# A change to a kernel

A Trainium2 kernel in Tile. Each change is traced through the code before it is run; then its result is given, and at the end why.

## The inputs

From the reference program:

~~~python
D_MODEL = 1024
BATCH = 1
SEQ = 512
DEPTH = 2
NUM_MIXERS = 4
RMS_EPS = 1e-6
ROPE_THETA = 500000.0
ATTN_BLOCK = 128
SSM_D_INNER = 2 * D_MODEL
SSM_HEAD_DIM = 64
SSM_N_HEADS = SSM_D_INNER // SSM_HEAD_DIM
SSM_D_STATE = 128
SSM_N_GROUPS = 8
SSM_CONV = 4
SSM_CHUNK = 128
SSM_BC_DIM = SSM_N_GROUPS * SSM_D_STATE
SSM_CONV_DIM = SSM_D_INNER + 2 * SSM_BC_DIM
SSM_IN_COLS = SSM_D_INNER + SSM_CONV_DIM + SSM_N_HEADS
SSM_DT_MIN = 0.001
SSM_DT_MAX = 0.1
MLA_N_HEADS = 16
MLA_Q_LORA = 3 * D_MODEL // 8
MLA_KV_LORA = D_MODEL // 4
MLA_NOPE_DIM = 128
MLA_ROPE_DIM = 64
MLA_V_DIM = 128
MLA_QK_DIM = MLA_NOPE_DIM + MLA_ROPE_DIM
MLA_WIDTH = MLA_N_HEADS * MLA_V_DIM
MLA_IN_COLS = MLA_Q_LORA + MLA_KV_LORA + MLA_ROPE_DIM + MLA_WIDTH
FOX_N_HEADS = 16
FOX_HEAD_DIM = 128
FOX_WIDTH = FOX_N_HEADS * FOX_HEAD_DIM
FOX_IN_COLS = 3 * FOX_WIDTH + FOX_N_HEADS + FOX_WIDTH
FOX_F_BIAS_MEAN = 3.0
DIL_CONFIGS = ((128, 1), (512, 4), (2048, 16))
DIL_N_HEADS = 8
~~~

The reference program's inputs, by name, type and shape:

~~~text
x: float32 [1, 512, 1024]
norm_w: float32 [2, 1024]
final_norm_w: float32 [1024]
ssm_in_w: float32 [1, 1024, 6176]
ssm_conv_w: float32 [1, 4, 4096]
ssm_conv_b: float32 [1, 4096]
ssm_dt_bias: float32 [1, 32]
ssm_A_log: float32 [1, 32]
ssm_D: float32 [1, 32]
ssm_norm_w: float32 [1, 2048]
ssm_out_w: float32 [1, 2048, 1024]
mla_in_w: float32 [1, 1024, 2752]
mla_q_norm_w: float32 [1, 384]
mla_kv_norm_w: float32 [1, 256]
mla_uq_w: float32 [1, 384, 3072]
mla_ukv_w: float32 [1, 256, 4096]
mla_out_w: float32 [1, 2048, 1024]
fox_in_w: float32 [0, 1024, 8208]
fox_f_bias: float32 [0, 16]
fox_out_w: float32 [0, 2048, 1024]
dil_in_w: float32 [0, 1024, 10240]
dil_out_w: float32 [0, 1024, 1024]
~~~

## The kernel

This version passes the check below. Parts that the changes do not touch are left out, as marked.

~~~python
import functools
import itertools
from contextlib import ExitStack
import numpy as np
import concourse.bass as bass
import concourse.tile as tile
from concourse import mybir
F32 = mybir.dt.float32
F32R = mybir.dt.float32r
AF = mybir.ActivationFunctionType
ALU = mybir.AluOpType
P = 128
T = 512
D = 1024
KD = D // P
NCH = T // P
EPS = 1e-6
NG = 8
NH = 32
MH = 16
QL, KVL = 384, 256
# ... lines 22 to 25 left out
K_N = 2048
U_IN, U_OUT0, U_M1, U_MZ, U_OUT1 = 0, 48, 64, 70, 86
S0P = (13.82, 14.2, 15.4, 15.6, 17.62)
SU = (0.64, 1.42)
P0 = (6.0, 6.8, 11.91, 15.25, 17.25, 24.88, 34.5)
P1 = (1.0, 2.4, 3.8, 12.0, 18.2)
# ... lines 32 to 46 stand in the diff
        self.st = net.st.pop(g)
        tri = lambda ap: ap.rearrange("p (c h) -> p c h", c=NCH)
        self.dt, self.dend, self.dtot = tri(net.dt[:]), tri(net.dend), tri(net.dtot)
        self.xw = self.wk.tile([P, 3, 4, 64], F32, tag="xw", name=net.nm("xw"), bufs=1)
        self.xdt = []
    def cb(self):
        nc, net, wk, v = self.nc, self.net, self.wk, self.nc.vector
        B, C = self.st["B"], self.st["C"]
        ch = lambda ap: ap.rearrange("p (c s) -> p c s", c=NCH)
        pb = net.ssd_aux()
        for c in range(3):
            s = slice(c * P, (c + 1) * P)
            nc.tensor.transpose(pb[:, s], B[:, s], net.ident)
        self.BT = wk.tile([P, 3 * P], F32, tag="BT", name=net.nm("BT"), bufs=1)
        nc.scalar.copy(self.BT[:], pb[:, :3 * P])
        pc = net.ssd_aux()
        for c in range(NCH):
# ... lines 64 to 66 left out
        v.tensor_tensor(ch(cb[:]), ch(pc[:]), net.triu[:, None, :].to_broadcast([P, NCH, P]), op=ALU.mult)
        for L in self.L:
            v.tensor_tensor(L[:], L[:], cb[:], op=ALU.mult)
    def x(self, j):
        nc, net, wk, v = self.nc, self.net, self.wk, self.nc.vector
        x = self.st[f"x{j}"]
        px = net.ssd_aux()
        for c in range(NCH):
# ... lines 75 to 77 left out
        xp = wk.tile([P, NCH, 2, 64], F32, tag="xdt", name=net.nm("xdt"), bufs=2)
        v.tensor_tensor(xp[:], px[:].rearrange("p (c h d) -> p c h d", c=NCH, h=2),
                        self.dt[:, :, h0:h0 + 2].unsqueeze(3).to_broadcast([P, NCH, 2, 64]), op=ALU.mult)
        v.tensor_tensor(self.xw[:, :, 2 * j:2 * j + 2, :], xp[:, :3],
                        self.dend[:, :3, h0:h0 + 2].unsqueeze(3).to_broadcast([P, 3, 2, 64]), op=ALU.mult)
        self.xdt.append(xp)
    def states(self):
        nc, net, wk, v = self.nc, self.net, self.wk, self.nc.vector
        ps = [net.ssd_aux(), net.ssd_aux()]
# ... lines 87 to 91 left out
        for c in range(3):
# ... lines 93 to 95 left out
            else:
                d = self.dtot[:, c, 4 * self.g:4 * self.g + 4].unsqueeze(2).to_broadcast([P, 4, 64])
                v.tensor_tensor(s[:], self.S[-1][:], d, op=ALU.mult)
                v.tensor_tensor(flat(s[:]), pp[c], flat(s[:]), op=ALU.add)
            self.S.append(s)
    def y(self):
        nc, net, wk, v, g = self.nc, self.net, self.wk, self.nc.vector, self.g
        C = self.st["C"]
        yds, yos, Es = [], [], []
        for j in range(2):
            E = wk.tile([P, T], F32, tag="E", name=net.nm("E"), bufs=2)
            h0 = 4 * g + 2 * j
            nc.sync.dma_start(E[:64, :], net.ea_d[h0:h0 + 1, :].to_broadcast([64, T]))
            nc.sync.dma_start(E[64:, :], net.ea_d[h0 + 1:h0 + 2, :].to_broadcast([64, T]))
            Es.append(E)
        for j in range(2):
            yo = net.ssd_aux()
            for c in range(1, NCH):
# ... lines 114 to 117 left out
        for j in range(2):
            yd = net.ps.tile([P, T], F32, tag="yd", name=net.nm("yd"), bufs=2)
            for c in range(NCH):
# ... lines 121 to 125 left out
        for j in range(2):
            E, yo, yd = Es[j], yos[j], yds[j]
            y = net.o16.tile([P, T], F32, tag="o", name=net.nm("y"))
            v.tensor_tensor(E[:, P:], yo[:, P:], E[:, P:], op=ALU.mult)
            d = net.cols[:, C_D + 2 * g + j:C_D + 2 * g + j + 1]
            v.scalar_tensor_tensor(y[:], self.st[f"x{j}"][:], d, yd[:], op0=ALU.mult, op1=ALU.add)
            v.tensor_tensor(y[:, P:], y[:, P:], E[:, P:], op=ALU.add)
            v.tensor_tensor(y[:], y[:], self.st[f"z{j}"][:], op=ALU.mult)
            self.ys.append(y)
class Net:
    def __init__(self, ctx, tc, t):
        self.ctx, self.tc, self.nc, self.t = ctx, tc, tc.nc, t
        self.n = 0
    def nm(self, s):
        self.n += 1
        return f"{s}_{self.n}"
    def build(self):
# ... lines 143 to 146 left out
        self.whi = pool("whi", 3)
        self.wlo = pool("wlo", 3)
        self.act = pool("act", 8)
        self.o16 = pool("o16", 16)
# ... lines 151 to 155 left out
        self.cols = const.tile([P, C_N], F32, name="cols")
        self.ident = const.tile([P, P], F32, name="ident")[:]
        self.rows = const.tile([P, 2 * NH], F32, name="rows")
        self.phase, self.group, self.before, self.head = "", [], [], None
        self.wqueue = nc.sync
        self.wq = []
# ... lines 162 to 167 stand in the diff
        for i in range(16):
            self.wq.append(("w", U_OUT0 + i))
        for i in range(6):
            self.wq.append(("w", U_M1 + i))
        self.wq += [("w", U_MZ + i) for i in range(3)] + [("ua", 0), ("w", U_MZ + 3), ("ub", 0), ("uc", 0), ("w", U_MZ + 4)]
        out = [("w", U_OUT1 + i) for i in range(16)]
        for h in range(14):
            j = h // 2 + 1
            self.wq += [("ua", j)] if h % 2 == 0 else [("ub", j), ("uc", j)]
            if h < 11:
                self.wq.append(("w", U_MZ + 5 + h))
            self.wq += [out.pop(0) for _ in range({11: 1, 12: 1, 13: 2}.get(h, 0))]
        self.wq += out
        with tc.tile_pool(name="ps_s", bufs=1, space=bass.MemoryType.PSUM) as ps, \
                tc.tile_pool(name="ssm", bufs=2) as wk:
            self.ps, self.wk = ps, wk
            self.ssm()
        with tc.tile_pool(name="ps_m", bufs=1, space=bass.MemoryType.PSUM, reuse_waits="tile") as ps, \
                tc.tile_pool(name="mla", bufs=2, reuse_waits="tile") as wk:
# ... lines 187 to 202 stand in the diff
        return i
    def S(self, out, in_, **k):
        if self.phase != "S":
            self.before = self.group
            self.phase, self.group = "S", []
        i = self.nc.scalar.activation(out, in_, AF.Silu, **k)
        self.link(i, self.before)
        self.group.append(i)
        return i
    def sched(self, feed, pieces=()):
        pieces = sorted(pieces, key=lambda p: p[0])
# ... lines 214 to 233 stand in the diff
        raw = self.wraw.tile([P, n], F32, tag="raw", name=self.nm("raw"))
        self.wqueue.dma_start(raw[:], self.t[kind][idx])
        return raw
    def split_weight(self, raw, cuts=()):
        nc = self.nc
        n = raw.shape[1]
        hi = self.whi.tile([P, n], F32R, tag="hi", name=self.nm("whi"))
# ... lines 241 to 247 stand in the diff
        return self.ps.tile([P, n], F32, tag="mm", name=self.nm("mm"), bufs=3)
    def passes(self, w, xh, xl, ks, base=0):
        hi, lo = w
        seq = []
        for k in range(ks):
            c = slice(base + k * P, base + (k + 1) * P)
            seq += [(hi[:, c], xh[k][:]), (hi[:, c], xl[k][:]), (lo[:, c], xh[k][:])]
        return seq
    def gemm(self, ps, w, xh, xl, ks, base=0):
        seq = self.passes(w, xh, xl, ks, base)
        for i, (a, b) in enumerate(seq):
            self.nc.tensor.matmul(ps, a, b, start=i == 0, stop=i == len(seq) - 1)
            if i % 6 == 5 and i < len(seq) - 1:
                yield 6 * 0.216
    def gemm2(self, ps, ws, xh, xl, ks):
        seqs = [self.passes(w, xh, xl, ks) for w in ws]
        for k in range(ks):
            for p, seq in zip(ps, seqs):
                for i in range(3 * k, 3 * k + 3):
                    self.nc.tensor.matmul(p, seq[i][0], seq[i][1], start=i == 0, stop=i == 3 * ks - 1)
# ... lines 268 to 274 stand in the diff
        lo = pool.tile([P, n], F32R, tag=tagp + "l", name=self.nm(tagp + "l"))
        nc.scalar.copy(hi[:], src)
        nc.vector.tensor_tensor(lo[:], src, hi[:].bitcast(F32), op=ALU.subtract)
        return hi, lo
    def rstd_of(self, pssum, n, pool=None, tags=("r0", "rt", "rr")):
# ... lines 280 to 283 left out
        self.E(r0[:], pssum, AF.Ln, scale=1.0 / n)
        self.E(r0[:], r0[:], AF.Exp, scale=-0.5)
        nc.vector.scalar_tensor_tensor(t[:], pssum, -0.5 / n, r0[:], op0=ALU.mult, op1=ALU.mult)
        nc.vector.tensor_tensor(t[:], t[:], r0[:], op=ALU.mult)
        nc.vector.scalar_tensor_tensor(r[:], t[:], 1.5, r0[:], op0=ALU.add, op1=ALU.mult)
        return r
    def eps_of(self, n):
        nc = self.nc
        if n not in self.epst:
            e = self.const.tile([P, 1], F32, name=f"eps{n}")
            nc.vector.memset(e[:], EPS * n / P)
# ... lines 295 to 297 left out
    def sumsq(self, tiles, n, pstag, pool=None, tags=("r0", "rt", "rr"), after=None):
        nc = self.nc
        acc = None
        for x in tiles:
# ... lines 302 to 305 left out
            if acc is None:
                acc = self.nrm.tile([P, T], F32, tag="sqa", name=self.nm("sqa"))
                nc.vector.tensor_scalar(acc[:], sq[:], self.eps_of(n), None, op0=ALU.add)
            else:
                nc.vector.tensor_tensor(acc[:], acc[:], sq[:], op=ALU.add)
        pool = pool or self.nrm
        hi = pool.tile([P, T], F32R, tag=tags[0], name=self.nm("sqh"))
        lo = pool.tile([P, T], F32R, tag=tags[1], name=self.nm("sql"))
        nc.scalar.copy(hi[:], acc[:])
        nc.vector.tensor_tensor(lo[:], acc[:], hi[:].bitcast(F32), op=ALU.subtract)
        ps = self.ps.tile([P, T], F32, tag=pstag, name=self.nm("pssq"), bufs=self.bufs[pstag])
        nc.tensor.matmul(ps[:], self.onesr[:], hi[:], start=True, stop=False)
        nc.tensor.matmul(ps[:], self.onesr[:], lo[:], start=False, stop=True)
        return ps[:]
    def ssm(self):
        tc, nc, t, wk = self.tc, self.nc, self.t, self.wk
        self.epst = {}
        self.st = {}
        self.bufs = {"aux": 3, "yd": 2, "mm": 3}
# ... lines 325 to 330 left out
        self.phase, self.group = "E", [self.head]
        raws = [self.wraw.tile([P, D], F32, tag="raw", name=self.nm("raw")) for _ in range(2)]
        self.wload = 2
        for k in range(KD):
# ... lines 335 to 337 left out
            if k % 2 == 0:
                s = slice(k * P, (k + 2) * P)
                for i, raw in enumerate(raws):
                    nc.sync.dma_start(raw[:, s], t["w"][i, :, s])
# ... lines 342 to 352 left out
        ws = [self.split_weight(raw, (256, 512, 768)) for raw in raws]
        for k in range(KD):
            a = self.o16.tile([P, T], F32R, tag="o", name=self.nm("vh"))
            b = self.o16.tile([P, T], F32R, tag="o", name=self.nm("vl"))
            last = nc.scalar.activation(a[:], self.xs[k][:], AF.Copy, scale=nw[:, k:k + 1])
            if k % 2 == 0:
                for w in ws:
                    next(w)
            nc.vector.scalar_tensor_tensor(b[:], self.xs[k][:], nw[:, k:k + 1], a[:].bitcast(F32), op0=ALU.mult,
                                           op1=ALU.subtract)
# ... lines 363 to 369 stand in the diff
        def norm0():
            pss = self.sumsq([x[:] for x in self.xs], D, "aux", after=last)
            box.append(self.rstd_of(pss, D))
        dt = self.ssm_dt(wdt, aux, vh, vl, lambda: box[0])
        step = lambda: next(dt, None)
        self.sched(self.ssm_in(0, None, None, (vh, vl, lambda: box[0] if box else None, 6)),
                   list(zip(S0P, (step, norm0, step, self.flush, step))))
        r = box[0]
        uh, ul = [], []
        def scaled():
            k = len(uh)
            u = wk.tile([P, T], F32, tag="u", name=self.nm("u"), bufs=3)
            nc.vector.scalar_tensor_tensor(u[:], self.xs[k][:], col(C_NW0 + k), r[:], op0=ALU.mult, op1=ALU.mult)
            a, b = self.split(u[:], "a", self.act)
# ... lines 384 to 387 left out
        for g in range(NG):
            ys, q = [], []
            pieces = [] if g == 0 else [(GN, late)]
            if g == 0:
                begin = lambda: q.append(SSD(self, 0, self.lexp(0), ys))
                pieces += [(SU[0] + SU[1] * k, scaled) for k in range(KD)]
                pieces += [(P0[0], step), (P0[1], step), (P0[1] + 0.1, begin)]
                at = P0[2:]
            else:
                q.append(SSD(self, g, self.lexp(g), ys))
                at = P1
            pieces += [(at[0], lambda: q[0].cb()), (at[1], lambda: q[0].x(0)), (at[2], lambda: q[0].x(1)),
                       (at[3], lambda: q[0].states()), (at[4], lambda: q[0].y())]
            if g + 1 < NG:
                mid = (vh, vl, lambda: r, MID) if g == 0 else (uh, ul, None, 0)
                self.sched(self.ssm_in(g + 1, uh, ul, mid), pieces)
                self.silus(g + 1)
                late = functools.partial(lambda g, ys: gn.extend(self.gnorm(g, ys)), g, ys)
            else:
                self.part = []
                pieces.append((G7, lambda: gn.extend(self.gnorm(g, ys))))
                self.sched(self.out_half(gn, 0, U_OUT0, [t["x"][k] for k in range(KD)]), pieces)
        self.run(self.out_half(gn, 1, U_OUT0, None))
        self.h = self.part
    def out_half(self, o, half, base, resid):
        nc = self.nc
        hs, ls = [], []
        for k in range(8):
            a, b = self.split(o[8 * half + k][:], "a", self.act)
            hs.append(a)
            ls.append(b)
        def add(m, ps):
            if half == 0:
# ... lines 421 to 424 left out
            nc.vector.tensor_tensor(r[:], ps[:], r[:], op=ALU.add)
        for m in range(KD - 2):
            w = self.weight("w", base + 8 * half + m)
            ps = self.mm()
            yield from self.gemm(ps[:], w, hs, ls, 8)
            add(m, ps)
            yield 6 * 0.216
        ws = [self.weight("w", base + 8 * half + m) for m in (KD - 2, KD - 1)]
        ps = [self.mm(), self.mm()]
        yield from self.gemm2([p[:] for p in ps], ws, hs, ls, 8)
        for i in range(2):
            add(KD - 2 + i, ps[i])
    def ssm_dt(self, wdt, aux, vh, vl, r):
        nc, wk, t = self.nc, self.wk, self.t
        w4 = wk.tile([P, KD, 4, NH], F32R, name="w4", bufs=1)
        for i in (0, 2):
            nc.scalar.copy(w4[:, :, i, :], wdt[:])
            nc.vector.tensor_tensor(w4[:, :, i + 1, :], wdt[:], w4[:, :, i, :].bitcast(F32), op=ALU.subtract)
        ps = aux()
# ... lines 444 to 450 left out
        nc.vector.tensor_tensor(d0[:], ps[:], r()[:], op=ALU.mult)
        yield
        pt = aux()
        for c in range(NCH):
            nc.tensor.transpose(pt[:, c * P:(c + 1) * P], d0[:, c * P:(c + 1) * P], self.ident)
        d1 = wk.tile([P, NCH, 4, NH], F32, name="d1", tag="u", bufs=3)
        nc.scalar.copy(d1[:].rearrange("p c a h -> p (c a h)"), pt[:])
        v = nc.vector
        sh = [P, NCH, NH]
        z = small("dz")
        z3 = z[:].rearrange("p (c h) -> p c h", c=NCH)
        v.tensor_tensor(z3, d1[:, :, 0, :], d1[:, :, 1, :], op=ALU.add)
        v.tensor_tensor(z3, z3, self.rows[:, None, 0:NH].to_broadcast(sh), op=ALU.add)
# ... lines 464 to 468 left out
        self.E(e[:], e[:], AF.Exp, scale=-1.0)
        v.tensor_scalar(y[:], e[:], 2.0, None, op0=ALU.add)
        v.reciprocal(y[:], y[:])
        v.tensor_tensor(y[:], y[:], e[:], op=ALU.mult)
        v.tensor_tensor(e[:], y[:], y[:], op=ALU.mult)
        v.tensor_scalar(q[:], e[:], 2.0 / 15, None, op0=ALU.mult)
        for n in (13, 11, 9, 7, 5, 3):
            v.scalar_tensor_tensor(q[:], q[:], 2.0 / n, e[:], op0=ALU.add, op1=ALU.mult)
        v.scalar_tensor_tensor(q[:], q[:], 2.0, y[:], op0=ALU.add, op1=ALU.mult)
        v.scalar_tensor_tensor(dt[:], z[:], 0.0, q[:], op0=ALU.max, op1=ALU.add)
        self.dt = dt
        nea = small("nea", NH)
        self.E(nea[:], self.rows[:, NH:2 * NH], AF.Exp)
        a4 = wk.tile([P, NCH, 4, NH], F32, name="a4", tag="u", bufs=3)
        v.scalar_tensor_tensor(a4[:, :, 0, :], dt[:].rearrange("p (c h) -> p c h", c=NCH), -1.0,
                               nea[:, None, :].to_broadcast(sh), op0=ALU.mult, op1=ALU.mult)
        v.tensor_copy(a4[:, :, 1:, :], a4[:, :, 0:1, :].to_broadcast([P, NCH, 3, NH]))
        a = small("da")
        v.tensor_copy(a[:].rearrange("p (c h) -> p c h", c=NCH), a4[:, :, 0, :])
        yield
        pa = aux()
        for c in range(NCH):
# ... lines 491 to 494 left out
        nc.scalar.copy(acT[:], pa[:])
        self.E(eac[:], acT[:], AF.Exp)
# ... lines 497 to 502 left out
        for c in range(NCH):
            nc.tensor.transpose(pq[:, c * P:(c + 1) * P], acT[:, c * P:(c + 1) * P], self.ident)
        self.ac = small("ac")
        v.tensor_copy(self.ac[:].rearrange("p (c h) -> p c h", c=NCH),
                      pq[:].rearrange("p (c a h) -> p c a h", c=NCH, a=4)[:, :, 0, :])
        pd = aux()
        nc.tensor.matmul(pd[:, 0:P], self.slow, a[:], start=True, stop=True)
        nc.tensor.matmul(pd[:, P:2 * P], self.ones, a[:], start=True, stop=True)
        de = small("dec", 2 * P)
        self.E(de[:], pd[:, :2 * P], AF.Exp)
        self.dend = de[:, :P]
        self.dtot = de[:, P:]
    def ssm_in(self, g, uh, ul, early):
        nc, wk = self.nc, self.wk
        col = lambda i: self.cols[:, i:i + 1]
        out, wait = {}, self.wait
        for i, (name, ct) in enumerate((("B", 16 + g), ("C", 24 + g), ("x0", 2 * g), ("x1", 2 * g + 1),
# ... lines 520 to 535 left out
            wait.append(functools.partial(self.ssm_evac, g, i, name, ct, ps, r, out))
# ... lines 537 to 540 left out
        self.st[g] = out
    def flush(self, n=8):
        while self.wait and n:
            self.wait.pop(0)()
            n -= 1
    def ssm_evac(self, g, i, name, ct, ps, r, out):
        nc, wk = self.nc, self.wk
# ... lines 548 to 550 left out
        src = ps
        if r is not None:
            src = o if i >= 4 else wk.tile([P, T], F32, tag="u", name=self.nm("raw"), bufs=3)
            nc.vector.tensor_tensor(src[:], ps[:], r()[:], op=ALU.mult)
        if i < 4:
            nc.scalar.activation(o[:], src[:], AF.Identity, bias=col(C_CB + ct), scale=col(C_CW + 4 * ct + 3))
            for d in (1, 2, 3):
                nc.vector.scalar_tensor_tensor(o[:, d:], src[:, :T - d], col(C_CW + 4 * ct + 3 - d),
                                               o[:, d:], op0=ALU.mult, op1=ALU.add)
        elif r is None:
            nc.scalar.copy(o[:], ps[:])
    def silus(self, g):
        for n in ("B", "C", "x0", "x1", "z0", "z1"):
            o = self.st[g][n]
            self.S(o[:], o[:])
    def lexp(self, g):
        nc, wk, v = self.nc, self.wk, self.nc.vector
        ac3 = self.ac[:].rearrange("p (c h) -> p c h", c=NCH)
        Ls = []
        for h in range(4):
            hh = 4 * g + h
            L = wk.tile([P, T], F32, tag="L", name=self.nm("L"), bufs=4)
            nc.sync.dma_start(L[:], self.ac_d[hh:hh + 1, :].to_broadcast([P, T]))
            on_act = h < LA[g > 1]
            for c in range(NCH):
                s = slice(c * P, (c + 1) * P)
                if on_act:
                    nc.scalar.activation(L[:, s], L[:, s], AF.Relu, bias=ac3[:, c, hh:hh + 1], scale=-1.0)
                else:
                    v.tensor_scalar(L[:, s], L[:, s], ac3[:, c, hh:hh + 1], 0.0, op0=ALU.subtract, op1=ALU.min)
            self.E(L[:], L[:], AF.Exp, scale=-1.0 if on_act else 1.0)
            Ls.append(L)
        return Ls
    def gnorm(self, g, ys):
        pss = self.sumsq([y[:] for y in ys], 256, "aux")
        r = self.rstd_of(pss, 256)
        for j, y in enumerate(ys):
            self.nc.vector.scalar_tensor_tensor(y[:], y[:], self.cols[:, C_SNW + 2 * g + j:C_SNW + 2 * g + j + 1], r[:],
                                                op0=ALU.mult, op1=ALU.mult)
        return ys
    def bank(self, name):
        return self.ps.tile([P, T], F32, tag="b", name=self.nm(name), bufs=8)
    def mla(self):
        tc, nc, t, wk = self.tc, self.nc, self.t, self.wk
        v = nc.vector
        self.bufs = {"b": 8}
# ... lines 597 to 601 left out
        hd = self.dram.tile([NCH, P, D], F32, name="hd")
        turned = hd[:].rearrange("c (j a) d -> a (c j) d", a=32)
        vh, vl = [], []
        for k in range(KD):
            h = self.h[k]
            a = self.act.tile([P, T], F32R, tag="ah", name=self.nm("vh"))
            b = self.act.tile([P, T], F32R, tag="al", name=self.nm("vl"))
            nc.scalar.activation(a[:], h[:], AF.Copy, scale=col(C_NW1 + k))
            v.scalar_tensor_tensor(b[:], h[:], col(C_NW1 + k), a[:].bitcast(F32), op0=ALU.mult, op1=ALU.subtract)
            vh.append(a)
            vl.append(b)
        cq = []
        pend = []
        for i in range(6):
            w = self.weight("w", U_M1 + i)
            ps = self.bank("mm")
            self.run(self.gemm(ps[:], w, vh, vl, KD))
# ... lines 619 to 621 left out
            if i >= 2:
                for k in (2 * i - 4, 2 * i - 3):
                    ht = wk.tile([P, T], F32, tag="ph", name=self.nm("ht"))
                    v.transpose(ht[:], self.h[k][:])
                    for b in range(4):
                        m = slice(32 * b, 32 * b + 32)
                        nc.sync.dma_start(turned[:, :, k * P + 32 * b:k * P + 32 * b + 32],
                                          ht[m, :].rearrange("a (j b) -> a j b", b=32))
            pend.append(ps)
            while pend and i >= NU:
# ... lines 632 to 649 stand in the diff
            yield from self.gemm(ps[:], w, vh, vl, KD)
            z = self.o16.tile([P, T], F32, tag="o", name=self.nm("z"))
            v.tensor_tensor(z[:], ps[:], r1[:], op=ALU.mult)
            zt.append(z)
            yield 8 * 0.216
# ... lines 655 to 665 stand in the diff
            ps = self.bank("mm")
# ... lines 667 to 699 stand in the diff
            for half in range(2):
                ps = self.bank("mm")
                for c2 in range(2):
                    c = 2 * half + c2
                    s = slice(c * P, (c + 1) * P)
                    seq = []
                    for k in range(2):
                        wc = slice(k * 256, k * 256 + 256)
                        seq += [(kh[k][:, s], wh[:, wc]), (kh[k][:, s], wl[:, wc]), (kl[k][:, s], wh[:, wc])]
                    for i, (a, b) in enumerate(seq):
                        nc.tensor.matmul(ps[:, c2 * 256:(c2 + 1) * 256], a, b, start=i == 0, stop=i == 5)
# ... lines 711 to 722 stand in the diff
            s = slice(b * P, (b + 1) * P)
            ps = self.bank("s")
            if b:
                seq = [(qa, kk[:, 0]), (qa, kk[:, 1]), (qb, kk[:, 0]), (r, k1), (r, k2)]
                for k, (x, y) in enumerate(seq):
# ... lines 728 to 732 left out
                nc.tensor.matmul(both, r[:, s], k12[:, :, :P], start=False, stop=True)
            p = self.res.tile([P, n], F32, tag="res", name=self.nm("p"))
            st = wk.tile([P, 4], F32, tag="st", name=self.nm("st"), bufs=8)
            mask = self.mask[:, T - n:]
            if b == 0:
# ... lines 738 to 756 stand in the diff
                    g = ("sqa", "r0", "rt", "sq")[kb]
                    pl = self.nrm.tile([P, T], F32R, tag=g, name=self.nm("pl"), bufs=SQ if g == "sq" else 1)
                else:
                    pl = wk.tile([P, n], F32R, tag=f"pl{kb}", name=self.nm("pl"), bufs=1)
                pl = pl[:, :n]
                nc.sync.dma_start(pl.bitcast(F32), pd[h % 2][kb * P:(kb + 1) * P, kb * P:])
                back[h, kb] = pl
        def turn(h, kb):
            n = T - kb * P
# ... lines 766 to 779 stand in the diff
            for k, (x, y) in enumerate(seq):
                nc.tensor.matmul(po[:, kb * P:], x, y, start=kb == 0 and k == 0, stop=kb == NCH - 1 and k == 2)
            if kb == NCH - 1:
                v.tensor_tensor(zt[h][:], po[:], zt[h][:], op=ALU.mult)
        def chain(*gs):
            for g in gs:
                yield from g
        self.hh = []
        def out0():
            yield from self.out_tok(zt, 0, hd)
        def norm(tiles, n, cw):
            at = (wk, ("qh", "ql", "s2"))
            pss = self.sumsq([x[:] for x in tiles], n, "b", *at)
            r = self.rstd_of(pss, n, *at)
            hs, ls = [], []
            for i, x in enumerate(tiles):
                v.scalar_tensor_tensor(x[:], x[:], col(cw + i), r[:], op0=ALU.mult, op1=ALU.mult)
                a = wk.tile([P, T], F32R, tag="ch", name=self.nm("ch"), bufs=5)
                b = wk.tile([P, T], F32R, tag="cl", name=self.nm("cl"), bufs=5)
                nc.scalar.copy(a[:], x[:])
                v.tensor_tensor(b[:], x[:], a[:].bitcast(F32), op=ALU.subtract)
                hs.append(a)
                ls.append(b)
            return hs, ls
        def steps(h):
            return [functools.partial(score, h, b) for b in range(NCH)] + [functools.partial(fetch, h)]
        outg = out0()
        self.run(zgemm(0))
        qh, ql = norm(cq[:3], QL, C_QW)
# ... lines 809 to 815 stand in the diff
        nc.scalar.copy(k1[lo, :], kr[lo, :])
        nc.scalar.copy(k2[hi, :], kr[hi, :])
        v.tensor_tensor(k2[lo, :], kr[lo, :], k1[lo, :].bitcast(F32), op=ALU.subtract)
        v.tensor_tensor(k1[hi, :], kr[hi, :], k2[hi, :].bitcast(F32), op=ALU.subtract)
        fa = front_a(0)
        self.run(itertools.islice(fa, 4))
# ... lines 822 to 879 stand in the diff
            r = self.hh[c][n]
            v.tensor_tensor(r[:, a:b], ps[:, a:b], r[:, a:b], op=ALU.add)
            if half == 0:
                return
            st = ss[c]
            sq = self.nrm.tile([P, T], F32, tag="sq", name=self.nm("sqt"), bufs=SQ)
# ... lines 886 to 892 stand in the diff
                x, sm = st[:, m:m + 1], st[:, 1:2]
                self.E(st[:, 4:5], x, AF.Ln, bias=sm)
                self.E(st[:, 5:6], st[:, 4:5], AF.Exp, scale=-0.5)
                v.tensor_scalar(st[:, 6:7], x, sm, -0.5, op0=ALU.add, op1=ALU.mult)
            v.tensor_tensor(r[:, a:b], r[:, a:b], self.fw[n][:, a:b], op=ALU.mult)
            if n == 1 and b == T:
                v.scalar_tensor_tensor(st[:, 7:8], st[:, 5:6], st[:, 6:7], st[:, 5:6], op0=ALU.mult, op1=ALU.mult)
                v.scalar_tensor_tensor(st[:, 8:9], st[:, 7:8], 1.5, st[:, 5:6], op0=ALU.add, op1=ALU.mult)
                r0, r1 = self.hh[c]
                nc.scalar.activation(r0[:], r0[:], AF.Copy, scale=st[:, 8:9])
                nc.sync.dma_start(t["out"][c, :, 0:T], r0[:])
                v.tensor_scalar(r1[:], r1[:], st[:, 8:9], None, op0=ALU.mult)
                nc.scalar.dma_start(t["out"][c, :, T:D], r1[:])
        for n in range(2):
            last = half == 1 and n == 1
            cuts = [(c, 0, T) for c in range(NCH)]
            if last:
                cuts[-1:] = [(NCH - 1, 0, T // 2), (NCH - 1, T // 2, T)]
            ps = [self.bank("ot") for _ in cuts]
# ... lines 912 to 924 stand in the diff
                    step(q, c, w2, n, (4, 5), False, False, a, b)
                    step(q, c, w3, n, (6, 7), False, True, a, b)
                    done(q, c, n, a, b)
                    yield 2.6
def hybrid_ssd_mla_kernel(tc, t):
    with ExitStack() as ctx, tc.manual_schedule(engines={mybir.EngineType.PE}):
# ... lines 931 to 945 left out
def _layout(x, norm_w, final_norm_w, ssm_in_w, ssm_conv_w, ssm_conv_b, ssm_dt_bias, ssm_A_log, ssm_D,
            ssm_norm_w, ssm_out_w, mla_in_w, mla_q_norm_w, mla_kv_norm_w, mla_uq_w, mla_ukv_w, mla_out_w, **_):
# ... lines 948 to 957 left out
    rope = mi[:, 640:704]
    m1 = tiles(np.concatenate([mi[:, :640], rope, rope], 1))
# ... lines 960 to 982 left out
def kernel(**inputs):
# ... lines 984 to 990 left out
    t["out"] = nc.dram_tensor("out_0_dram", (NCH, P, D), F32, kind="ExternalOutput").ap()
# ... lines 992 to 995 left out
~~~

## The check

Each version is built for the chip and then run in the instruction-level simulator with its race detector on. The run must end, and the outputs must be finite and agree with the reference within bounds. A version can fail by a data race, a semaphore race, a deadlock, NaN or inf, wrong values, a read of memory that it has not written, or a refusal by the build. The simulator fills memory that was never written with NaN and refuses most reads of bytes that still belong to an earlier tile. Tile gives a tile its slot at its first write; tiles of one tag take their slots in the order in which the code first writes them, while other ready work may be reordered; a deadlock over slots is found when the kernel is built.

## Change 1, to the kernel above

~~~diff
--- before.py
+++ after.py
@@ -32,15 +32,24 @@
 GN = 16.84
 G7 = 33.0
 SF = (0.6, 1.0, 2.0, 3.2, 8.0)
-SC = (0.0, 0.1, 0.18, 0.28, 0.5)
-TU = (0.02, 0.08, 0.38, 0.55)
-PR = (0.4, 0.56, 0.72, 0.94)
-KO = (3, 4, 5, 8, 10)
+SC = (0.0, 0.1, 0.18, 0.28, 0.55)
+TU = (0.12, 0.22, 0.46, 0.66)
+PR = (0.28, 0.4, 0.66, 0.94)
+VB = 4.4
+ZS = 0.44
+KO = (4, 4, 4, 8, 10)
 MID = 4
 NU = 1
 LA = (3, 1)
-OA = 8
+OA = 2
 SQ = 2
+class Later:
+    def __init__(self, fn, lag):
+        self.fn, self.lag, self.done = fn, lag, False
+    def now(self):
+        if not self.done:
+            self.done = True
+            self.fn()
 class SSD:
     def __init__(self, net, g, L, ys):
         self.net, self.nc, self.wk, self.g, self.L, self.ys = net, net.nc, net.wk, g, L, ys
@@ -162,6 +171,7 @@
         self.wpos = self.wload = 0
         self.wraws = []
         self.wready = {}
+        self.later, self.wlater, self.cuts = [], [], {}
         for g in range(NG):
             for i in range(6):
                 self.wq.append(("w", U_IN + 6 * g + i))
@@ -187,16 +197,32 @@
             self.ps, self.wk = ps, wk
             with tc.manual_schedule(engines={mybir.EngineType.SP}):
                 self.mla()
-    LOOK = 1
+    lagging = False
+    def defer(self, fn, lag=1):
+        e = Later(fn, lag)
+        if self.lagging:
+            self.later.append(e)
+        else:
+            e.now()
+        return e
+    def tick(self):
+        for e in list(self.later):
+            e.lag -= 1
+            if e.lag <= 0:
+                e.now()
+        self.later = [e for e in self.later if not e.done]
+    look = 1
     def link(self, ins, others):
-        for o in others:
+        for o in () if self.lagging else others:
             self.tc.add_manual_dep(ins.ins, o.ins.name, mybir.DependencyInfo(
                 mybir.DependencyClass.NoSync, mybir.DependencyReason.DATA), reason="table order")
-    def E(self, out, in_, func, **k):
+    def table(self):
         if self.phase != "E":
             pre = self.nc.scalar.preload_act_table_set("natural_log_exp_and_others")
             self.link(pre, self.group)
             self.phase, self.group, self.head = "E", [pre], pre
+    def E(self, out, in_, func, **k):
+        self.table()
         i = self.nc.scalar.activation(out, in_, func, **k)
         self.link(i, [self.head])
         self.group.append(i)
@@ -214,20 +240,26 @@
         done = 0.0
         for cost in feed:
             done += cost
+            self.tick()
             while pieces and pieces[0][0] <= done:
                 pieces.pop(0)[1]()
         for _, fn in pieces:
             fn()
     def weight(self, kind, idx):
         key = (kind, idx)
-        self.prefetch(self.wq.index(key) + 1 + self.LOOK)
-        return self.wready.pop(key)
+        self.prefetch(self.wq.index(key) + 1 + self.look)
+        w, e = self.wready.pop(key)
+        e.now()
+        return w
     def prefetch(self, want):
+        while self.wlater:
+            self.wlater.pop(0).now()
         while self.wload < min(want + 1, len(self.wq)):
             self.wraws.append(self.load_weight(*self.wq[self.wload]))
             self.wload += 1
         while self.wpos < min(want, len(self.wq)):
-            self.wready[self.wq[self.wpos]] = list(self.split_weight(self.wraws.pop(0)))[-1]
+            w = list(self.split_weight(self.wraws.pop(0)))[-1]
+            self.wready[self.wq[self.wpos]] = w, self.wlater[-1]
             self.wpos += 1
     def load_weight(self, kind, idx):
         n = {"w": 1024, "ua": 1024, "ub": 640, "uc": 512}[kind]
@@ -241,7 +273,8 @@
         lo = self.wlo.tile([P, n], F32R, tag="lo", name=self.nm("wlo"))
         for a, b in zip((0, *cuts), (*cuts, n)):
             nc.scalar.copy(hi[:, a:b], raw[:, a:b])
-            nc.vector.tensor_tensor(lo[:, a:b], raw[:, a:b], hi[:, a:b].bitcast(F32), op=ALU.subtract)
+            self.wlater.append(self.defer(functools.partial(
+                nc.vector.tensor_tensor, lo[:, a:b], raw[:, a:b], hi[:, a:b].bitcast(F32), op=ALU.subtract)))
             yield
         yield hi, lo
     def mm(self, n=T):
@@ -268,7 +301,7 @@
             yield 6 * 0.216
     def run(self, g):
         for _ in g:
-            pass
+            self.tick()
     def split(self, src, tagp, pool, n=T, tag=None):
         nc = self.nc
         hi = pool.tile([P, n], F32R, tag=tagp + "h", name=self.nm(tagp + "h"))
@@ -363,7 +396,7 @@
             vh.append(a)
             vl.append(b)
         for i, w in enumerate(ws):
-            self.wready[self.wq[i]] = next(w)
+            self.wready[self.wq[i]] = next(w), self.wlater[-1]
         self.wpos = 2
         self.ssd_aux = aux
         box, self.wait = [], []
@@ -632,18 +665,24 @@
                 o = self.o16.tile([P, T], F32, tag="o", name=self.nm("cq"))
                 v.tensor_tensor(o[:], pend.pop(0)[:], r1[:], op=ALU.mult)
                 cq.append(o)
-        def rope(raw):
+        def swap(raw):
             sw = wk.tile([P, T], F32, tag="rsw", name=self.nm("rsw"), bufs=1)
             for i in range(4):
                 j = i ^ 1
                 nc.gpsimd.dma_start(sw[32 * i:32 * i + 32, :], raw[32 * j:32 * j + 32, :])
+            return sw
+        def rope(raw, sw):
             v.tensor_tensor(raw[:], raw[:], self.cosT, op=ALU.mult)
             v.tensor_tensor(sw[:], sw[:], self.sinT, op=ALU.mult)
             v.tensor_tensor(raw[:], raw[:], sw[:], op=ALU.add)
             return raw
         lo, hi = slice(0, 64), slice(64, 128)
         zt = []
-        F = [{} for _ in range(8)]
+        F = [{"w": []} for _ in range(8)]
+        def settle(f):
+            for e in f["w"]:
+                e.now()
+            f["w"] = []
         def zgemm(i):
             w = self.weight("w", U_MZ + i)
             ps = self.bank("mm")
@@ -655,11 +694,19 @@
         def zsilu(m):
             for i in range(4 * m, 4 * m + 4):
                 self.S(zt[i][:], zt[i][:])
+            if m:
+                self.table()
         def ksplit(src):
             k = wk.tile([P, 2, T], F32R, tag="k", name=self.nm("k"))
             nc.scalar.copy(k[:, 0], src)
-            v.tensor_tensor(k[:, 1], src, k[:, 0].bitcast(F32), op=ALU.subtract)
-            return k
+            return k, self.defer(functools.partial(
+                v.tensor_tensor, k[:, 1], src, k[:, 0].bitcast(F32), op=ALU.subtract))
+        def qsplit(src):
+            a = wk.tile([P, T], F32R, tag="qh", name=self.nm("qh"))
+            b = wk.tile([P, T], F32R, tag="ql", name=self.nm("ql"))
+            nc.scalar.copy(a[:], src)
+            return (a, b), self.defer(functools.partial(
+                v.tensor_tensor, b[:], src, a[:].bitcast(F32), op=ALU.subtract))
         def front_a(j):
             f = F[j]
             w = self.weight("ua", j)
@@ -667,33 +714,43 @@
             yield from self.gemm(ps[:], w, qh, ql, 3)
             raw = wk.tile([P, T], F32, tag="rraw", name=self.nm("rraw"), bufs=1)
             nc.scalar.copy(raw[:], ps[:])
-            rot = rope(raw)
-            s1 = wk.tile([P, T], F32R, tag="s1", name=self.nm("s1"), bufs=1)
-            s2 = wk.tile([P, T], F32R, tag="s2", name=self.nm("s2"), bufs=2)
-            nc.scalar.copy(s1[lo, :], rot[lo, :])
-            nc.scalar.copy(s2[hi, :], rot[hi, :])
-            v.tensor_tensor(s1[hi, :], rot[lo, :], s1[lo, :].bitcast(F32), op=ALU.subtract)
-            v.tensor_tensor(s2[lo, :], rot[hi, :], s2[hi, :].bitcast(F32), op=ALU.subtract)
-            f["r", 0], f["r", 1] = s1, s2
+            sw = swap(raw)
             yield 0.2
             ps = self.bank("mm")
             yield from self.gemm(ps[:], w, qh, ql, 3, 384)
-            f["q", 0] = self.split(ps[:], "q", wk)
+            f["q", 0], e = qsplit(ps[:])
+            f["w"].append(e)
             yield 0.2
             ps = self.bank("mm")
             yield from self.gemm(ps[:], w, kh, kl, 2, 768)
-            f["k", 0] = ksplit(ps[:])
+            f["k", 0], e = ksplit(ps[:])
+            f["w"].append(e)
+            rot = rope(raw, sw)
+            s1 = wk.tile([P, T], F32R, tag="s1", name=self.nm("s1"), bufs=1)
+            s2 = wk.tile([P, T], F32R, tag="s2", name=self.nm("s2"), bufs=2)
+            f["r", 0], f["r", 1] = s1, s2
+            def casts():
+                nc.scalar.copy(s1[lo, :], rot[lo, :])
+                nc.scalar.copy(s2[hi, :], rot[hi, :])
+            def rests():
+                ea.now()
+                v.tensor_tensor(s1[hi, :], rot[lo, :], s1[lo, :].bitcast(F32), op=ALU.subtract)
+                v.tensor_tensor(s2[lo, :], rot[hi, :], s2[hi, :].bitcast(F32), op=ALU.subtract)
+            ea = self.defer(casts, 1)
+            f["w"].append(self.defer(rests, 2))
             yield 1.3
         def front_b(j):
             f = F[j]
             w = self.weight("ub", j)
             ps = self.bank("mm")
             yield from self.gemm(ps[:], w, qh, ql, 3)
-            f["q", 1] = self.split(ps[:], "q", wk)
+            f["q", 1], e = qsplit(ps[:])
+            f["w"].append(e)
             yield 0.2
             ps = self.bank("mm")
             yield from self.gemm(ps[:], w, kh, kl, 2, 384)
-            f["k", 1] = ksplit(ps[:])
+            f["k", 1], e = ksplit(ps[:])
+            f["w"].append(e)
             yield 1.3
             wh, wl = self.weight("uc", j)
             f["v"] = []
@@ -711,12 +768,14 @@
                 va = wk.tile([P, T], F32R, tag="va", name=self.nm("va"), bufs=3)
                 vb = wk.tile([P, T], F32R, tag="vb", name=self.nm("vb"), bufs=3)
                 nc.scalar.copy(va[:], ps[:])
-                v.tensor_tensor(vb[:], ps[:], va[:].bitcast(F32), op=ALU.subtract)
+                f["w"].append(self.defer(functools.partial(
+                    v.tensor_tensor, vb[:], ps[:], va[:].bitcast(F32), op=ALU.subtract)))
                 f["v"].append((va, vb))
                 yield 1.3
         pd = [self.dram.tile([T, T], F32, name=f"pd{i}") for i in range(2)]
         def score(h, b):
             f, i = F[h // 2], h % 2
+            settle(f)
             (qa, qb), kk = f["q", i], f["k", i]
             r = f["r", i]
             n = P * (b + 1)
@@ -738,19 +797,26 @@
                 v.tensor_tensor(p[:], ps[:, P:2 * P], mask, op=ALU.add)
                 mask = p[:]
             v.tensor_tensor_reduce(p[:], ps[:, :n], mask, -SCALE, 3.0e38, ALU.add, ALU.min, st[:, 0:1])
-            self.E(p[:], p[:], AF.Exp, scale=-1.0, bias=st[:, 0:1], accum_out=st[:, 1:2])
-            v.reciprocal(st[:, 2:3], st[:, 1:2])
-            v.tensor_scalar(p[:], p[:], st[:, 2:3], None, op0=ALU.mult)
-            pb = wk.tile([P, T], F32, tag="pb", name=self.nm("pb"))
-            v.transpose(pb[:, :n], p[:])
-            turned = pd[h % 2][:].rearrange("(j a) q -> a j q", a=32)
-            for i in range(4):
-                q = b * P + 32 * i
-                nc.sync.dma_start(turned[:, :n // 32, q:q + 32],
-                                  pb[32 * i:32 * i + 32, :n].rearrange("a (j q) -> a j q", q=32))
+            p_exp = self.defer(functools.partial(
+                self.E, p[:], p[:], AF.Exp, scale=-1.0, bias=st[:, 0:1], accum_out=st[:, 1:2]))
+            def finish():
+                p_exp.now()
+                v.reciprocal(st[:, 2:3], st[:, 1:2])
+                v.tensor_scalar(p[:], p[:], st[:, 2:3], None, op0=ALU.mult)
+                pb = wk.tile([P, T], F32, tag="pb", name=self.nm("pb"))
+                v.transpose(pb[:, :n], p[:])
+                turned = pd[h % 2][:].rearrange("(j a) q -> a j q", a=32)
+                for i in range(4):
+                    q = b * P + 32 * i
+                    nc.sync.dma_start(turned[:, :n // 32, q:q + 32],
+                                      pb[32 * i:32 * i + 32, :n].rearrange("a (j q) -> a j q", q=32))
+            ends.append(self.defer(finish, 2))
+        ends = []
         parts, acc = [[] for _ in range(MH)], {}
         back = {}
         def fetch(h):
+            while ends:
+                ends.pop(0).now()
             for kb in range(NCH):
                 n = T - kb * P
                 if h % 2:
@@ -766,14 +832,17 @@
             pl = back[h, kb]
             ph = wk.tile([P, T], F32R, tag="ph", name=self.nm("ph"))
             nc.scalar.copy(ph[:, :n], pl.bitcast(F32))
-            v.tensor_tensor(pl, pl.bitcast(F32), ph[:, :n].bitcast(F32), op=ALU.subtract)
-            parts[h].append((ph, pl))
+            e = self.defer(functools.partial(
+                v.tensor_tensor, pl, pl.bitcast(F32), ph[:, :n].bitcast(F32), op=ALU.subtract))
+            parts[h].append((ph, pl, e))
         def product(h, kb):
             f, i, n = F[h // 2], h % 2, T - kb * P
             if kb == 0:
                 acc[h] = self.bank("po")
             po = acc[h]
-            ph, pl = parts[h][kb]
+            settle(f)
+            ph, pl, e = parts[h][kb]
+            e.now()
             va, vb = f["v"][kb // 2]
             s = slice((kb % 2) * 256 + i * P, (kb % 2) * 256 + (i + 1) * P)
             seq = [(va[:, s], ph[:, :n]), (vb[:, s], ph[:, :n]), (va[:, s], pl[:, :n])]
@@ -809,7 +878,7 @@
         self.run(zgemm(1))
         kh, kl = norm(cq[3:5], KVL, C_KW)
         self.run(zgemm(2))
-        kr = rope(cq[5])
+        kr = rope(cq[5], swap(cq[5]))
         k12 = wk.tile([P, 2, T], F32R, name="k12", bufs=1)
         k1, k2 = k12[:, 0], k12[:, 1]
         lo, hi = slice(0, 64), slice(64, 128)
@@ -822,58 +891,66 @@
         self.run(zgemm(3))
         zsilu(0)
         self.run(fa)
-        self.sched(chain(front_b(0), zgemm(4)), list(zip(SF, steps(0))))
-        for h in range(MH):
-            if h and h % 4 == 0:
-                zsilu(h // 4)
-            feed, cost = [], 0.0
-            j = h // 2 + 1
-            if h < 14:
-                feed.append(front_a(j) if h % 2 == 0 else front_b(j))
-                cost += 5.2 if h % 2 == 0 else 5.9
-            if h < 11:
-                feed.append(zgemm(5 + h))
-                cost += 5.2
-            if h >= 11:
-                k = KO[h - 11]
-                feed.append(itertools.islice(outg, k))
-                cost += 1.3 * k
-            at = SC if h + 1 < MH else ()
-            pieces = [(x * cost, fn) for x, fn in zip(at, steps(h + 1))]
-            pieces += [(x * cost, functools.partial(turn, h, b)) for b, x in enumerate(TU)]
-            pieces += [(x * cost, functools.partial(product, h, b)) for b, x in enumerate(PR)]
-            self.sched(chain(*feed), pieces)
-        self.run(outg)
-        self.run(self.out_tok(zt, 1, None))
+        E = mybir.EngineType
+        with self.tc.manual_schedule(engines={E.SP, E.DVE, E.Activation, E.Pool}):
+            self.lagging, self.look = True, 2
+            self.sched(chain(front_b(0), zgemm(4)), list(zip(SF, steps(0))))
+            for h in range(MH):
+                feed, cost = [], 0.0
+                j = h // 2 + 1
+                if h < 14:
+                    feed.append(front_a(j) if h % 2 == 0 else front_b(j))
+                    cost += 5.2 if h % 2 == 0 else 5.9
+                if h < 11:
+                    feed.append(zgemm(5 + h))
+                    cost += 5.2
+                if h >= 11:
+                    k = KO[h - 11]
+                    feed.append(itertools.islice(outg, k))
+                    cost += 1.3 * k
+                at = SC if h + 1 < MH else ()
+                pieces = [(x * cost, fn) for x, fn in zip(at, steps(h + 1))]
+                pieces += [(x * cost, functools.partial(turn, h, b)) for b, x in enumerate(TU)]
+                at = [x * cost for x in PR]
+                if h % 2 and h < 14:
+                    at[1] = min(at[1], VB)
+                pieces += [(x, functools.partial(product, h, b)) for b, x in enumerate(at)]
+                if h and h % 4 == 0:
+                    pieces.append((ZS * cost, functools.partial(zsilu, h // 4)))
+                if h == 10:
+                    pieces.append((0.8 * cost, functools.partial(self.cut, zt, 0, 4)))
+                self.sched(chain(*feed), pieces)
+            self.run(outg)
+            self.run(self.out_tok(zt, 1, None))
+    def cut(self, o, half, n):
+        done = self.cuts.setdefault(half, [])
+        while len(done) < min(n, 8):
+            src = o[8 * half + len(done)][:]
+            a = self.act.tile([P, T], F32R, tag="ah", name=self.nm("ah"))
+            b = self.act.tile([P, T], F32R, tag="al", name=self.nm("al"))
+            self.nc.scalar.copy(a[:], src)
+            done.append((a, b, self.defer(functools.partial(
+                self.nc.vector.tensor_tensor, b[:], src, a[:].bitcast(F32), op=ALU.subtract))))
     def out_tok(self, o, half, hd):
         nc, wk, v, t = self.nc, self.wk, self.nc.vector, self.t
-        hs, ls = [], []
-        def ready(n):
-            while len(hs) < min(n, 8):
-                a, b = self.split(o[8 * half + len(hs)][:], "a", self.act)
-                hs.append(a)
-                ls.append(b)
-        ready(OA)
-        if half == 0:
-            for c in range(NCH):
-                r = [self.o16.tile([P, T], F32, tag="o", name=self.nm("hr")) for _ in range(2)]
-                for n in range(2):
-                    nc.sync.dma_start(r[n][:], hd[c, :, n * T:(n + 1) * T])
-                self.hh.append(r)
-        else:
+        self.cut(o, half, OA)
+        hl = self.cuts[half]
+        if half:
             self.fw = [wk.tile([P, T], F32, tag=g, name=self.nm("fw"), bufs=1) for g in ("rraw", "rsw")]
             for n in range(2):
                 nc.sync.dma_start(self.fw[n][:], t["fw"][:, n * T:(n + 1) * T])
             ss = [wk.tile([P, 16], F32, name=f"ss{c}", bufs=1) for c in range(NCH)]
-            e = wk.tile([P, 1], F32, name="epsd", bufs=1)
-            v.memset(e[:], EPS)
+            ed = wk.tile([P, 1], F32, name="epsd", bufs=1)
+            v.memset(ed[:], EPS)
         def step(ps, c, w, n, ks, start, stop, a=0, b=T):
             hi, lo = w
             s = slice(c * P, (c + 1) * P)
             seq = []
             for q, k in enumerate(ks):
                 m = slice(q * T + a, q * T + b)
-                seq += [(hs[k][:, s], hi[:, m]), (ls[k][:, s], hi[:, m]), (hs[k][:, s], lo[:, m])]
+                x, y, e = hl[k]
+                e.now()
+                seq += [(x[:, s], hi[:, m]), (y[:, s], hi[:, m]), (x[:, s], lo[:, m])]
             for i, (x, y) in enumerate(seq):
                 nc.tensor.matmul(ps[:, a:b], x, y, start=start and i == 0, stop=stop and i == 5)
         def done(ps, c, n, a=0, b=T):
@@ -886,7 +963,7 @@
             m = 2 * n + (a > 0)
             nc.scalar.activation(sq[:, a:b], r[:, a:b], AF.Square, scale=D ** -0.5, accum_out=st[:, m:m + 1])
             if n == 0:
-                v.tensor_tensor(st[:, 1:2], st[:, 0:1], e[:], op=ALU.add)
+                v.tensor_tensor(st[:, 1:2], st[:, 0:1], ed[:], op=ALU.add)
             elif b < T:
                 v.tensor_tensor(st[:, 1:2], st[:, 1:2], st[:, m:m + 1], op=ALU.add)
             else:
@@ -912,13 +989,23 @@
             base = U_OUT1 + 8 * half + 4 * n
             for u in range(2 if last else 4):
                 w = self.weight("w", base + u)
-                ready(2 * u + 2 + OA)
+                self.cut(o, half, 2 * u + 2 + OA)
+                if half == 0 and n == 0 and u == 2:
+                    for _, _, e in hl:
+                        e.now()
+                    for c in range(NCH):
+                        r = [self.o16.tile([P, T], F32, tag="o", name=self.nm("hr")) for _ in range(2)]
+                        for m in range(2):
+                            nc.sync.dma_start(r[m][:], hd[c, :, m * T:(m + 1) * T])
+                        self.hh.append(r)
                 for q, (c, a, b) in zip(ps, cuts):
                     step(q, c, w, n, (2 * u, 2 * u + 1), u == 0, u == 3, a, b)
                     if b == T:
                         yield 1.3
                     if u == 3:
                         done(q, c, n)
+                if half == 0 and n == 1:
+                    self.cut(o, 1, 2 * u + 2)
             if last:
                 w2, w3 = self.weight("w", base + 2), self.weight("w", base + 3)
                 for q, (c, a, b) in zip(ps, cuts):
~~~

### Trace

1. Hunks in order.
- Constants: SC, TU, PR, KO, OA change; VB, ZS and class `Later` are new.
- `build`: lists `later` and `wlater`, and dict `cuts`. `defer`, `tick`, `look`; `link` does nothing while lagging; `table` is split out of `E`.
- `sched` and `run` tick; `weight`, `prefetch`, `split_weight` defer the low half (tags raw, hi, lo).
- `rope` becomes `swap` plus `rope` (rsw). `ksplit`, `qsplit`, `front_a`, `front_b` defer (k, qh, ql, s1, s2, vb).
- `score`, `fetch`, `turn`, `product` defer (res, st, pb, ph, pl).
- The main loop puts DVE, Activation, Pool and SP in code order, with look 2.
- `out_tok`: `cut` replaces `ready` (ah, al); the hd loads move to u == 2 (tag o).

2. Names. `later`, `wlater` and `cuts` are set in `build` before `ssm`, and `lagging = False` is a class attribute, so SSM defers run at once. The first weights store `next(w), self.wlater[-1]`; that entry is already done. `rests` calls `ea.now()`, and `ea` is bound one line before `rests` is deferred. `ends` is bound before any `score` call. In `out_tok`, `ed` replaces `e` in `done`, and `step` binds its own `e`. No unbound name is left.

3. Can PE read a low half before its write is emitted? `weight` ends in `e.now()`. `score` and `product` call `settle(f)`, covering q, k, s1/s2 and vb. `product` calls `e.now()` for pl, `step` for ah/al. `fetch` empties `ends` before reading pd, and `finish` calls `p_exp.now()` first. Every reader has a closing call.

4. Three hi slots with look 2. `weight` at index i splits through i+2, so i, i+1, i+2 are live and i-1 must have no matmul still to be emitted. front_a emits all three gemms before zgemm asks; front_b finishes ub before uc. Does outg pause inside a weight? Each u has four yields, so KO = 4, 4, 4, 8 pauses after whole u's (counts 4, 8, 12, 20); the next 10 stop at 30, inside n=1, u=3, but only outg follows. The last pair `w2, w3` are the final two entries, and `min(want, len(self.wq))` stops further splits. wq order (out0; ua7, out1; ub7, uc7, out2) matches use.

5. Change from look 1 to 2 at ub0: raws i+2 and i+3 load before i+1 is split. The wraw count is left out. At two slots, which the initial pair suggests, raw i+3 on Pool waits for the split of i+1; its ACT copy and DVE subtraction need nothing that Pool issues later. No cycle.

6. va and vb, three slots. Take h=1. front_b(1) yields at 1.296, 1.496, 2.796, 4.096, 5.396. The second va copy is emitted after 4.096 and needs the slot of F[0]'s first va, whose last reader is product(1,1). VB = 4.4 fires that only at 5.396, later in the code. Is this a cycle now that ACT is in order? product(1,1) on PE needs ph of turn(1,1), at 0.22*11.1 = 2.44, emitted at 2.796, before the blocked copy. Its pl subtraction is emitted by the tick at 4.096. F[0]'s va and vb are old, and po was opened by product(1,0) at 4.096. Between the copy and product(1,1) PE has nothing that awaits ACT. PE goes on, frees the slot, and ACT resumes; the deferred vb holds DVE meanwhile, but product(1,1) needs no later DVE work. The same numbers hold at h=7 and h=13, since cost is 11.1 there too. The wait resolves.

7. ph, two slots. Code order is turn0, turn1, product0, product1 or turn2, and so on. TU[3] and PR[2] tie at 0.66; the stable sort emits turn3 first, which needs ph1, freed by product1. turn2 needs product0, at 0.28 before 0.46. Nothing on ACT waits on itself.

8. `p` in tag res, held two ticks. Even h with a front: scores 0 and 1 after 1.296, score 2 after 2.79, once finish 0 and 1 were ticked; two are live. At h=14 the feed is only outg in steps of 1.3: scores 0 and 1 at 1.3, score 2 at 2.6, and finish 0 ticks at 3.9. Three p tiles are live, so fewer than three res slots would block DVE on itself. The pool's count is left out. The lines for `r` in `out_half`, which presumably draw the eight residual tiles from it, are also left out, so this place stays open. st has eight slots for at most four.

9. Single-slot tags. s1 of j+1 is written at h=2j, after score(2j) at h=2j-1. s2 has two slots for r1 of j and j+1. rraw and rsw are reused every second h, and by fw after h=12. pl tags alternate by parity: fetch(h+1) follows every product of h-1. q and k, two slots each: the old half's scores are emitted one h earlier.

10. act, eight slots. `cut(zt, 0, 4)` at h=10 needs vh/vl released. 0.8*10.4 = 8.32; zgemm(15) yields at 5.588, 6.884, 8.18, 9.908, so the cut runs at 9.908, after its last matmul. Half 1 cuts come after each n=1 step: `self.cut(o, 1, 2 * u + 2)` reuses the two tiles just read. zt[14] and zt[15] are cut at u=3, when outg is drained after the sched of h=15, hence after product(15,3).

11. Tag o: eight hr tiles need zt[0..7] released. At u=2 `cut` reaches 8, and every `e.now()` precedes the loads. `done` first uses hh at u=3. zsilu(m) at 0.44 precedes the multiplication at 0.94.

12. Banks at h=12: four ot, one po, and mm and s tiles whose reads are emitted at once or by the next tick; within eight. n=1's four ot follow n=0's `done`.

13. Tables. `link` is empty while lagging, but ACT runs in code order and `table` acts at emission. Silus before the region could at worst meet another table; the Trainium skill's ScalarE page says a back-end pass puts a load before each activation needing one. Values hold.

14. New operand legality: `swap`, `qsplit` and `cut` use the former engines, memories and dtypes; Pool only starts DMAs. No new tag grows SBUF.

15. Weighing. Riskiest access is the second va copy in step 6, closed by turn(h,1) and its subtraction being emitted before it. The remaining doubt is unseen slot counts (res, step 8), where a failure would be a deadlock found at build. Forecast: the check is passed.

Verdict before the run: it passes the check (chance of passing: 76 in 100).

### Result

The version passed the check. It also gave the right result on a Trainium2 chip.

## Why change 1 passed

A near version deadlocked:

~~~text
DeadlockException: Deadlock detected!
Tile whi_1433_7065 (needed by I-7067, InstTensorCopy from kernel.py::275) is waiting for a slot of tag 'hi' of pool 'whi' (bufs=3); all of that tag's slots are held by whi_1384_6858, whi_1409_6954, whi_1429_7030.
Tile s_1454_7151 (needed by I-7152, InstMatmult from kernel.py::787) is waiting for a slot of tag 'b' of pool 'ps_m' (bufs=8); all of that tag's slots are held by mm_1435_7068, mm_1445_7108, ot_1424_7024, ot_1425_7025, ot_1426_7026, s_1436_7076, s_1439_7084, s_1448_7131.
If the tiles on a line above must be live at the same time, raise bufs= for their tag or give some of them another tag.
  line 1079, in kernel: with tile.TileContext(nc) as tc:
~~~

From that version to this one:

~~~diff
--- before.py
+++ after.py
@@ -38,5 +38,5 @@
 VB = 4.4
 ZS = 0.44
-KO = (3, 4, 5, 8, 10)
+KO = (4, 4, 4, 8, 10)
 MID = 4
 NU = 1
~~~

The place that could break is the pause of `outg` between values of `h`. `whi` has 3 slots, and with `look = 2` asking for `out0` has already split `ua7` and `out1`, and asking for `ua7` then splits `ub7`. So `out0` must have no matmul still to emit when h=12 starts. Each `u` of `out_tok` yields 1.3 four times, once per `c`; `KO = (4, 4, 4, 8, 10)` stops at 4, 8, 12 and 20, after whole weights.

With the near version's 3 at h=11, `out0` lacks its `c = 3` step, which the code emits after `front_a(7)`. The ACT copy for `whi_1433_7065`, likely `ub7`, then waits on three held slots, likely `out0`, `ua7` and `out1`. ACT follows code order, so later evacuations stop behind it. PE, also in code order, stops at `s_1454_7151` with all eight banks held, before it reaches that step. The message lists exactly three `ot` tiles, so the fourth was never written.

The original also had 3, but `LOOK = 1` split only `out1` at `ua7`, which fits three slots, and ACT was not held to code order there.

The rule is from the code and the message: a slot is freed only after its tile's last use, and that last use must not stand on PE behind work that waits for that slot.

The trace in hindsight. Step 4 decided it: "i-1 must have no matmul still to be emitted", tested with pauses at 4, 8, 12, 20 and 30, which recount correctly (half 0 has 32 yields). That is the condition the near version broke. Step 15 instead ranked the second va copy as riskiest; its closing in step 6 holds, with yields 1.296, 1.496, 2.796, 4.096 and 5.396 and cost 11.1.

Step 5 guessed two raw slots, and step 8 rested on the left-out `res` count and guessed at `out_half`. The pass shows those slots suffice for a deadlock-free build. Step 12 closed "within eight" without a full count; the pass settles that too.

To carry over. When weight lookahead grows and the engines are put in code order, check every point where a generator is paused: a weight still half used there must fit in the slots beside the weights that are split and still in use at the same time before the generator resumes.
